# A change to a kernel

A Trainium2 kernel in raw Bass. Each change is traced through the code before it is run; then its result is given, and at the end why.

## The inputs

From the reference program:

~~~python
D_MODEL = 1024
BATCH = 1
SEQ = 256
DEPTH = 2
DEC_BATCH = 8
DEC_SEQ = 1
PAST_LEN = 256
PAGE_SIZE = 128
N_HEADS = 16
HEAD_DIM = D_MODEL // N_HEADS
MOBA_BLOCK = 256
MOBA_TOPK = 3
QUERY_CHUNK = 64
CONV_WIDTH = 31
D_FF = 2816
N_EXPERTS = 8
MOE_TOPK = 2
D_FF_EXPERT = 3584
EXPERT_GROUP = 128
N_ATTN_LAYERS = (DEPTH + 1) // 2
N_CONV_LAYERS = DEPTH // 2
LN_EPS = 1e-5
DEEPNORM_ALPHA = (2 * DEPTH) ** 0.25
DEEPNORM_BETA = (8 * DEPTH) ** -0.25
kernel_name = 'moba_conformer_moe_decoder_step'
~~~

The reference program's inputs, by name, type and shape:

~~~text
x_prompt: float32 [1, 256, 1024]
x_sample: float32 [8, 1, 1024]
cache_k: float32 [1, 20, 128, 16, 64]
cache_v: float32 [1, 20, 128, 16, 64]
state_conv: float32 [1, 8, 30, 1024]
page_table: int32 [8, 2]
c_prompt: float32 [1, 1024]
c_sample: float32 [8, 1024]
ada_w: float32 [2, 1024, 6144]
ada_b: float32 [2, 6144]
ln_g: float32 [2, 2, 1024]
ln_b: float32 [2, 2, 1024]
attn_w_qkv: float32 [1, 1024, 3072]
attn_w_o: float32 [1, 1024, 1024]
conv_w_pw1: float32 [1, 1024, 2048]
conv_b_pw1: float32 [1, 2048]
conv_w_dw: float32 [1, 31, 1024]
conv_b_dw: float32 [1, 1024]
conv_ln_g: float32 [1, 1024]
conv_ln_b: float32 [1, 1024]
conv_w_pw2: float32 [1, 1024, 1024]
conv_b_pw2: float32 [1, 1024]
ffn_w1: float32 [1, 1024, 2816]
ffn_w3: float32 [1, 1024, 2816]
ffn_w2: float32 [1, 2816, 1024]
moe_w_router: float32 [1, 1024, 8]
moe_b_router: float32 [1, 8]
moe_w1: float32 [1, 8, 1024, 3584]
moe_w3: float32 [1, 8, 1024, 3584]
moe_w2: float32 [1, 8, 3584, 1024]
~~~

## The kernel

This version passes the check below. Parts that the changes do not touch are left out, as marked.

~~~python
from contextlib import ExitStack
import concourse.bass as bass
from concourse import mybir
F32 = mybir.dt.float32
F32R = mybir.dt.float32r
I32 = mybir.dt.int32
U32 = mybir.dt.uint32
ALU = mybir.AluOpType
ACT = mybir.ActivationFunctionType
AX = mybir.AxisListType
P = 128
D = 1024
KC = D // P
TP = 256
NS = 8
T = TP + NS
TILES = ((0, 128), (128, 128), (256, NS))
H, HD = 16, 64
PAST = 256
PAGES = PAST // P
CW = 31
FF = 2816
FM = FF // P
NE = 8
# ... lines 25 to 32 stand in the diff
RING = 7
SLOTW = 2048
UNITS = 2
UW = SLOTW // UNITS
SPLITS = 4
AHEAD = SPLITS // UNITS
TURN = 2
PARTS = 4
NBANK = 6
PRM_LNG, PRM_LNB, PRM_PW1, PRM_BDW, PRM_CLG, PRM_CLB, PRM_PW2, PRM_DW = 96, 128, 160, 176, 184, 192, 200, 256
CHUNKS = ((0, 2), (2, 2), (4, 2), (6, 1))
NCH = len(CHUNKS)
WBUF = 3
def expert_slots():
    slots = []
    for p in range(NCH + 1):
        if p < NCH:
            slots += [("w1", p, i) for i in range(2 * CHUNKS[p][1])]
            slots += [("w3", p, i) for i in range(2 * CHUNKS[p][1])]
        if p:
            slots += [("w2", p - 1, i) for i in range(2 * CHUNKS[p - 1][1])]
    return slots
EXPERT_SLOTS = expert_slots()
ES = len(EXPERT_SLOTS)
LAST_W1 = [EXPERT_SLOTS.index(("w1", p, 2 * CHUNKS[p][1] - 1)) for p in range(NCH)]
LAST_W3 = [EXPERT_SLOTS.index(("w3", p, 2 * CHUNKS[p][1] - 1)) for p in range(NCH)]
TURN_AT = [n + 2 for n in LAST_W3]
TURN_HALVES = {n + b: (p, b) for p, n in enumerate(TURN_AT[:-1]) for b in range(2)}
Y_AT = (2, 5)
GATE_AT, GATE_ROWS_AT, NEXT_AT = 10, 24, 24
X_SMALL_AT, X_LARGE_AT, X_BIG_AT = (35, 36), (33, 36), (32, 34, 36, 38)
BIG = (208, 176)
WIDE = max(BIG)
SLOT_ROWS = BIG + (P,) + 4 * (SMALL,)
SLOTS = len(SLOT_ROWS)
SEQUENCE = (("small", 0), ("big", 0), ("small", 1), ("big", 1), ("small", 2), ("large", 0), ("small", 3), ("small", 4))
FIXED = len(SEQUENCE)
MAX_LOOPED = 5
SLOT_OF = {("big", b): b for b in range(len(BIG))}
SLOT_OF["large", 0] = len(BIG)
SLOT_OF.update({("small", q): len(BIG) + q for q in range(1, 5)})
GROUPS = FE // 256
BEHIND = 2
def second_rows(b):
    n = BIG[b] - P
    return 2 * n if n <= SMALL else n
def big_slots():
    slots = []
    for j in range(GROUPS + BEHIND):
        if j < GROUPS:
            slots += [("w1", j), ("w3", j)]
        if j >= BEHIND:
            slots.append(("w2", j - BEHIND))
    return slots
BIG_SLOTS = big_slots()
assert len(BIG_SLOTS) == ES
Y_BIG_AT = (1, 3)
BIG_GATE_AT, BIG_NEXT_AT, BIG_SCALE_AT = 10, 13, 16
TAIL = ES - BEHIND - 1
def build(nc, x_prompt, x_sample, cache_k, cache_v, state_conv, page_table, c_prompt, c_sample,
          ada_w, ada_b, ln_g, ln_b, attn_w_qkv, attn_w_o, conv_w_pw1, conv_b_pw1, conv_w_dw,
          conv_b_dw, conv_ln_g, conv_ln_b, conv_w_pw2, conv_b_pw2, ffn_w1, ffn_w3, ffn_w2,
          moe_w_router, moe_b_router, moe_w1, moe_w3, moe_w2,
          y_prompt, y_sample, nk_prompt, nv_prompt, nk_sample, nv_sample, nc_prompt, nc_sample):
    ctx = ExitStack()
    with ctx:
        def sb(name, shape, dt=F32, at=ctx):
            return at.enter_context(nc.sbuf_tensor(name, shape, dt))
        sems = {}
        def ev(name):
            if name not in sems:
                sems[name] = ctx.enter_context(nc.semaphore(name))
            return sems[name]
        ring = sb("ring", [P, RING, SLOTW])
        xT = sb("xT", [P, KC, T])
        hT = sb("hT", [P, KC, T])
        h_hi = sb("h_hi", [P, KC, T], F32R)
        h_lo = sb("h_lo", [P, KC, T], F32R)
        w_hi_all = sb("w_hi", [P, WBUF * SLOTW + KC * NS], F32R)
        w_lo_all = sb("w_lo", [P, WBUF * SLOTW + KC * NS], F32R)
# ... lines 113 to 116 left out
        prm = sb("prm", [P, 512])
# ... lines 118 to 120 left out
        mean_w = sb("mean_w", [P, P])
        before = sb("before", [P, P])
        iota_e = sb("iota_e", [P, NE])
        iota_place = sb("iota_place", [P, LIST])
        eps_t = sb("eps_t", [P, 1])
        roots = sb("roots", [P, 2 * T])
        std, rstd = roots[:, 0:T], roots[:, T:2 * T]
        warm = sb("warm", [P, 1])
        t8 = sb("t8", [P, KC, NS])
        fuse_a = sb("fuse_a", [P, KC, 9])
        fuse_b = sb("fuse_b", [P, KC, 9])
        wr = sb("wr", [P, KC, NE])
        br = sb("br", [1, NE])
        pages_sb = sb("pages_sb", [1, NS * PAGES], I32)
        arow_sb = sb("arow_sb", [P, 2, 512])
        cT_sb = sb("cT_sb", [P, KC * 32])
        cT = cT_sb[:, :].rearrange("p (c n) -> p c n", n=32)
        fold = sb("fold", [P, 9])[:, :]
        banks = ctx.enter_context(nc.psum_tensor("banks", [P, 8, 512], F32))
        pre = ExitStack()
        arena_w = 14700
        arena = sb("arena", [P, arena_w], at=pre)
        def carve(start):
            at = [start]
            def take(n, parts=P):
                a = at[0]
                at[0] += n
                assert at[0] <= arena_end, at[0]
                return arena[0:parts, a:a + n]
            return take
        arow = [arow_sb[:, i, :] for i in range(2)] + [arena[:, arena_w - (i + 1) * 512:arena_w - i * 512] for i in range(2)]
        arena_end = arena_w - 2 * 512
        A = carve(0)
        qkT = A(2 * KC * T).rearrange("p (c t) -> p c t", t=T)
        v_tok = A(2 * D).rearrange("p (i n) -> p i n", i=2)
        v_s = A(D, NS)
        kx = A(2 * D)
        kx_tok = kx.rearrange("p (i n) -> p i n", i=2)
        kx_s = A(D)
        scT = A(2 * P).rearrange("p (g r) -> p g r", g=2)
        S_p = A(2 * 384).rearrange("p (i n) -> p i n", i=2)
        P_p = A(2 * 384).rearrange("p (i n) -> p i n", i=2)
        pt_flat = A(2 * 384)
        PT_p = pt_flat.rearrange("p (i n) -> p i n", i=2)
        dist_p = A(384)
        dist_s = A(PAST)
        e16 = A(16)
        e8 = A(NS)
        e8T = rstd[0:NS, 0:P]
        slope8 = A(H)
        slope8_c = A(1)
        st_p = A(16)
        ss = A(H, NS)
        t16 = A(H)
        s_self = A(8)
        diag = std[:, P:2 * P]
        PD = std[0:NS, 0:P]
        r_off = 2 * KC * T + 2 * D + D + 2 * D + D + 2 * P + 4 * 384
        rows = arena[:, r_off:r_off + 512].rearrange("p (i n) -> p i n", i=4)
        c_off = 2 * KC * T + 2 * D + D + 2 * D + D + 2 * P
        c_rows = arena[0:9, c_off:c_off + D]
        zflat = zT[:, :, :].rearrange("p c t -> p (c t)")
        q_s = zflat[0:NS, 0:D]
        prod = zflat[:, D:2 * D].rearrange("p (g n) -> p g n", g=2)
        own_pv = zflat[:, 0:D]
        S_s, P_s = zflat[:, D:D + PAST], zflat[:, D + PAST:D + 2 * PAST]
        PT_s = zflat[:, D + 2 * PAST:D + 2 * PAST + PAGES * NS * 32].rearrange("p (g q e r) -> p g q e r", g=PAGES, q=4, e=2)
        sq = arena[:, 0:KC * T].rearrange("p (c t) -> p c t", t=T)
        B = carve(0)
        sg = B(2 * T).rearrange("p (i t) -> p i t", i=2)
        gm = B(2 * T).rearrange("p (i t) -> p i t", i=2)
        C = carve(0)
        st_rows = C(2 * D).rearrange("p (i n) -> p i n", i=2)
        _ = C(KC * T - 2 * D)
        up = C(KC * (CW - 1 + TP)).rearrange("p (c t) -> p c t", c=KC)
        us = C(KC * NS * CW).rearrange("p (c n j) -> p c n j", c=KC, n=NS)
        ydw = C(KC * T).rearrange("p (c t) -> p c t", t=T)
        sgc = C(2 * T).rearrange("p (i t) -> p i t", i=2)
        us_prod = C(NS * CW).rearrange("p (n j) -> p n j", n=NS)
        tmp_c = C(T)
        dw_diag = C(DIAGS * P).rearrange("p (i n) -> p i n", i=DIAGS)
        u_p = C(D, CW - 1)
        u_s = C(D, NS)
        pre.close()
        ffn = ExitStack()
        sb("norm_and_gate_rows", [P, KC * T], at=ffn)
        g_hi_f = sb("g_hi_f", [P, FM, T], F32R, at=ffn)
        g_lo_f = sb("g_lo_f", [P, FM, T], F32R, at=ffn)
        ffn.close()
        moe = ExitStack()
        x_s = sb("x_s", [P, KC, 2, SMALL], F32R, at=moe)
        x_all = sb("x_all", [P, KC * 2 * WIDE], F32R, at=moe)
        x_m = x_all[:, 0:2 * KC * P].rearrange("p (s k n) -> p s k n", s=2, k=KC)
        x_big = [x_all[:, 0:KC * 2 * w].rearrange("p (k n) -> p k n", k=KC) for w in BIG]
        g_buf = sb("g_buf", [P, 2, SLOTW], F32R, at=moe)
        h_rows = sb("h_rows", [P, 2, 1024], at=moe)
        g_cols = roots[:, 0:512]
        sel_s = sb("sel_s", [P, 3, SMALL], F32R, at=moe)
        sel_m = sb("sel_m", [P, 3, WIDE], F32R, at=moe)
        joint = cT_sb[:, 0:SMALL]
        iota_twice = cT_sb[:, SMALL:SMALL + P]
        iota_slot = sb("iota_slot", [P, WIDE], at=moe)
        slot_key = sb("slot_key", [P, NE], at=moe)
        slot_top = sb("slot_top", [P, 8], at=moe)
        slot_oh = sb("slot_oh", [P, SLOTS, NE], at=moe)
        slot_rank = sb("slot_rank", [P, SLOTS, 3], at=moe)
        slot_gate = sb("slot_gate", [P, SLOTS, 3], at=moe)
        slot_id = sb("slot_id", [P, SLOTS], at=moe)
        slot_e = sb("slot_e", [P, SLOTS], I32, at=moe)
        slot_rows = sb("slot_rows", [P, SLOTS], at=moe)
        taken_off = sb("taken_off", [P, NE], at=moe)
        logit = sb("logit", [P, 3, NE], at=moe)
        top = sb("top", [P, 3, 8], at=moe)
        topi = sb("topi", [P, 3, 8], U32, at=moe)
        topf = sb("topf", [P, 3, 2], at=moe)
        dif = sb("dif", [P, 3], at=moe)
        edif = sb("edif", [P, 3], at=moe)
        gts = sb("gts", [P, 3, 2], at=moe)
        oh = sb("oh", [P, 2, 3, NE], at=moe)
        sel = sb("sel", [P, 3, NE], at=moe)
        rank_w = sb("rank_w", [P, 3, NE], at=moe)
        gate_w = sb("gate_w", [P, 3, NE], at=moe)
        rank_c = sb("rank_c", [P, 3], at=moe)
        rank_m = sb("rank_m", [P, 3], at=moe)
        gate_c = sb("gate_c", [P, 3], at=moe)
        cnt = sb("cnt", [P, NE], at=moe)
        listed = sb("listed", [P, NE], at=moe)
        scan = sb("scan", [P, 2, 2 * NE], at=moe)
        place = sb("place", [P, NE], at=moe)
        rows_flat = h_rows[:, :, :].rearrange("p b n -> p (b n)")
        scratch = arow_sb[:, :, :].rearrange("p i n -> p (i n)")
        rank_terms, gate_terms = (scratch[:, i * SLOTS * 3 * NE:(i + 1) * SLOTS * 3 * NE].rearrange("p (r i e) -> p r i e", r=SLOTS, i=3) for i in range(2))
        id_terms = scratch[:, 384:384 + SLOTS * NE].rearrange("p (r e) -> p r e", r=SLOTS)
        off_terms = scratch[:, 448:448 + SLOTS * NE].rearrange("p (e r) -> p e r", e=NE)
        at_place, at_value = (scratch[:, 512 + i * 64:512 + i * 64 + LIST * NE].rearrange("p (i e) -> p i e", i=LIST) for i in range(2))
        n_items = sb("n_items", [P, 4], I32, at=moe)
        expert_of = sb("expert_of", [P, LIST], I32, at=moe)
        list_f = sb("list_f", [P, LIST], at=moe)
        h_tok_hi = [h_hi[:, :, :].rearrange("p c t -> p (c t)")[:, i * D:(i + 1) * D] for i in range(2)]
        h_tok_lo = [h_lo[:, :, :].rearrange("p c t -> p (c t)")[:, i * D:(i + 1) * D] for i in range(2)]
        h_tok_hi.append(sb("h_tok_hi2", [P, D], F32R, at=moe)[:, :])
        h_tok_lo.append(sb("h_tok_lo2", [P, D], F32R, at=moe)[:, :])
        hflat = hT[:, :, :].rearrange("p c t -> p (c t)")
        out_sb = hflat[:, 0:D]
        gsel_t = hflat[:, D:D + 384].rearrange("p (i n) -> p i n", i=3)
        gs = hflat[:, D + 384:D + 384 + T]
        gs_second = hflat[:, D + 384 + T:D + 384 + 2 * T]
        out_second = arow_sb[:, :, :].rearrange("p i n -> p (i n)")
        big_part = [rows_flat[:, 2 * WIDE * i:2 * WIDE * (i + 1)] for i in range(4)]
        gsel_second = rows_flat[:, 8 * WIDE:8 * WIDE + 3 * 96].rearrange("p (i n) -> p i n", i=3)
        g_flat = g_buf[:, :, :].rearrange("p b n -> p (b n)")
        y_rows = [ring[:, i, 0:D] for i in range(3)]
        moe.close()
        stream = []
        w_qkv, w_o = attn_w_qkv[0], attn_w_o[0]
        def block(name, w, c0, k0=0, kn=KC, split=True):
            src = w[k0 * P:(k0 + kn) * P, c0:c0 + 256].rearrange("(k p) n -> p k n", p=P)
            stream.append((name, [(0, kn * 256, kn, src, None)], "split" if split else "pe"))
        def ada(layer, j):
            for half in range(2):
                src = ada_w[layer][half * 512:(half + 1) * 512, j * 512:(j + 1) * 512].rearrange("(k p) n -> p k n", p=P)
                stream.append((("ada", layer, j, half), [(0, SLOTW, 4, src, None)], "pe"))
        def pages(name, cache, n, consumer):
            stream.append((name, [(g * D, D, 1, cache, (n, g)) for g in range(PAGES)], consumer))
        fillers = [(0, j) for j in range(4, 12)] + [(1, j) for j in range(12)]
        beside_norm = [fillers[KC + 4 * i:KC + 4 * i + 4] for i in range(3)]
# ... lines 287 to 333 left out
        index = {s[0]: n for n, s in enumerate(stream)}
# ... lines 335 to 337 left out
        split_no = {name: q for q, name in enumerate(splits)}
        used = {}
        freed = {}
        for n, (_n, loads, _who) in enumerate(stream):
# ... lines 342 to 375 left out
        def sequence(small, big, large):
            v = 0
            for w, (kind, i) in enumerate(SEQUENCE):
# ... lines 379 to 403 left out
        class Steps:
# ... lines 405 to 416 left out
            def reach(self, behind):
                self.eng.wait_ge(self.sem, self.n[id(self.sem)] - behind)
# ... lines 419 to 426 left out
        def _(pe):
# ... lines 428 to 444 left out
            def dense(slots, x_hi, x_lo, behind=None):
                for s in slots:
                    wait_split(s)
                    for m in range(2):
                        bk = group((s, m))
                        for k in range(KC):
                            hi, lo = halves(s, k, m)
                            for i, (w, x) in enumerate(((hi, x_hi), (hi, x_lo), (lo, x_hi))):
# ... lines 453 to 551 left out
            for k in range(KC):
                bk = group(("xT", k))
                for i, (t0, tn) in enumerate(TILES):
# ... lines 555 to 558 left out
            bk = group("prm")
            for i, r in enumerate((128, 80, 128, 120)):
# ... lines 561 to 693 left out
            for cb in range(4):
                two = [group(("f2", cb, m)) for m in range(2)]
                for kb in range(3):
# ... lines 697 to 700 left out
                    for m in range(2):
                        for k in range(min(KC, FM - kb * KC)):
                            hi, lo = halves(name, k, m)
                            g = kb * KC + k
                            for i, (w, x) in enumerate(((hi, g_hi_f), (hi, g_lo_f), (lo, g_hi_f))):
# ... lines 706 to 717 left out
            def taps(c):
                pe.wait_ge(ev("u_chunk_ready"), c // 2 + 1)
                bk = group(("taps", c))
                for i in range(PE_TAPS):
                    pe.wait_ge(ev("diag_ready"), c * PE_TAPS + i + 1)
                    j = CW - PE_TAPS + i
                    mm = pe.matmul(bk[:, 0:TP], dw_diag[:, (c * PE_TAPS + i) % DIAGS, :], up[:, c, j:j + TP],
                                   start=(i == 0), stop=(i == PE_TAPS - 1))
                    if i < PE_TAPS - 1:
# ... lines 727 to 748 left out
            for c in range(KC - 2):
                mean_chunk(2, ydw, c)
            def turn_u():
                pe.wait_ge(ev("u_ready"), 1)
                turn("u_p", lambda c: up[:, c, TP:TP + CW - 1], CW - 1, 2)
                turn("u_s", lambda c: us[:, c, :, CW - 1], NS, 2)
            norm(2, ydw, sq, beside=beside_norm[2], between=turn_u)
# ... lines 756 to 765 left out
            for i, (t0, tn) in enumerate(TILES):
# ... lines 767 to 770 left out
            for i, (t0, tn) in enumerate(TILES):
# ... lines 772 to 774 left out
            for i, (t0, tn) in enumerate(TILES):
# ... lines 776 to 778 left out
            for i, (t0, tn) in enumerate(TILES):
# ... lines 780 to 783 left out
            def gather(width, chunks, at, sel):
                for k in chunks:
                    for s, h in enumerate((h_tok_hi, h_tok_lo)):
# ... lines 787 to 872 left out
            def unit(w, v, n, x_passes, g_passes):
# ... lines 874 to 877 left out
                if kind == "w2":
# ... lines 879 to 881 left out
                    for t in (2 * part, 2 * part + 1):
                        for b in range(2):
                            c = slice((t % 2) * 1024 + b * 512, (t % 2) * 1024 + (b + 1) * 512)
                            for i, (g, y) in enumerate(g_passes(p, t, hi[:, c], lo[:, c])):
# ... lines 886 to 888 left out
                else:
# ... lines 890 to 892 left out
                    for kk in range(each):
                        k = each * part + kk
                        for b in range(wide):
                            c = slice(kk * width + b * 512, kk * width + (b + 1) * 512)
                            for i, (x, y) in enumerate(x_passes(k, hi[:, c], lo[:, c])):
# ... lines 898 to 963 left out
            def big_unit(b, w, n):
# ... lines 965 to 969 left out
                if kind == "w2":
# ... lines 971 to 974 left out
                    def rows_of_first(t, h):
                        c = slice(t * D + h * 512, t * D + (h + 1) * 512)
                        first, first_low = g[:, t, 0:P], g[:, t, 2 * width - P:2 * width]
                        for i, (x, y) in enumerate(((first, hi), (first, lo), (first_low, hi))):
# ... lines 979 to 981 left out
                    def rows_of_second(t, h):
# ... lines 983 to 989 left out
                        for i, (x, y) in enumerate(passes):
# ... lines 991 to 1040 left out
            for half in range(2):
                pe.wait_ge(ev("y_ready"), half + 1)
                for i, (t0, tn) in enumerate(TILES):
# ... lines 1044 to 1048 left out
        def _(act):
# ... lines 1050 to 1098 left out
            def affine(n, g, b):
                act.wait_ge(ev("z_rooted"), n + 1)
                for c in range(KC):
                    act.activation(xT[:, c, :], zT[:, c, :], ACT.Identity, bias=prm[:, b + c:b + c + 1],
                                   scale=prm[:, g + c:g + c + 1]).then_inc(ev("affine_ready"), 1)
# ... lines 1104 to 1118 left out
            def exps(c):
                for hh in range(2):
                    act.wait_ge(ev("scores_ready"), 2 * c + hh + 1)
                    for i, cols in enumerate((slice(0, P), slice(P, 384))):
# ... lines 1123 to 1183 left out
            def diagonals(n0, n1):
                for n in range(n0, n1):
                    c, i = divmod(n, PE_TAPS)
                    if n >= DIAGS:
                        cc, ii = divmod(n - DIAGS, PE_TAPS)
                        if ii == PE_TAPS - 1:
                            act.wait_ge(psum_filled, where[("taps", cc)] + 1)
                        else:
                            act.wait_ge(ev("diag_used"), cc * (PE_TAPS - 1) + ii + 1)
                    j = CW - PE_TAPS + i
                    act.activation(dw_diag[:, n % DIAGS, :], ident[:, :], ACT.Copy,
                                   scale=prm[:, PRM_DW + j * KC + c:PRM_DW + j * KC + c + 1]).then_inc(ev("diag_ready"), 1)
            for m in range(KC):
# ... lines 1197 to 1200 left out
                act.activation(sgc[:, m % 2, :], bk[:, 0:T], ACT.Sigmoid,
                               bias=prm[:, PRM_PW1 + KC + m:PRM_PW1 + KC + m + 1]).then_inc(ev("sigmoid_ready"), 1)
                if m % 2:
# ... lines 1204 to 1207 left out
                    if m > 1:
                        diagonals((m - 3) * PE_TAPS + DIAGS, (m - 1) * PE_TAPS)
                    diagonals((m - 1) * PE_TAPS, (m - 1) * PE_TAPS + DIAGS)
            diagonals((KC - 2) * PE_TAPS + DIAGS, KC * PE_TAPS)
            affine(1, PRM_LNG + KC, PRM_LNB + KC)
            norm(2, ydw, sq)
# ... lines 1214 to 1217 left out
            for p in range(4):
                act.wait_ge(ev("conv_normed"), p + 1)
                for c in (2 * p, 2 * p + 1):
                    act.activation(hT[:, c, :], ydw[:, c, :], ACT.Silu, scale=prm[:, PRM_CLG + c:PRM_CLG + c + 1],
                                   bias=prm[:, PRM_CLB + c:PRM_CLB + c + 1]).then_inc(ev("conv_silu_ready"), 1)
# ... lines 1223 to 1238 left out
            for i, (t0, tn) in enumerate(TILES):
# ... lines 1240 to 1272 left out
            def small(q, w, v, before, after):
                for n in range(ES):
# ... lines 1275 to 1281 left out
                    for p, (j, wide) in enumerate(CHUNKS):
# ... lines 1283 to 1298 left out
            def large(d, w, v, looped, before=None, after=None):
# ... lines 1300 to 1302 left out
                for n in range(ES):
# ... lines 1304 to 1307 left out
                    for p, (j, wide) in enumerate(CHUNKS):
# ... lines 1309 to 1335 left out
            for half in range(2):
                for i, (t0, tn) in enumerate(TILES):
                    act.copy(y_rows[i][0:tn, half * 512:(half + 1) * 512], see(("y", half, i))[0:tn, :]).then_inc(ev("y_tok_ready"), 1)
        @block_.vector
        def _(dve):
# ... lines 1341 to 1356 left out
            def ada_turn():
# ... lines 1358 to 1360 left out
                bias = prm[:, layer * 48 + 4 * j:layer * 48 + 4 * j + 4].unsqueeze(2).to_broadcast([P, 4, 9])
# ... lines 1362 to 1403 left out
            def fuse(g, b, layer, k):
                scale, shift = (adaT[:, layer, kk * KC:(kk + 1) * KC, :] for kk in (k + 1, k))
                settle()
                for out, v in ((fuse_a, g), (fuse_b, b)):
                    step(dve.tensor_tensor(out[:, :, :], scale, prm[:, v:v + KC].unsqueeze(2).to_broadcast([P, KC, 9]), ALU.mult))
# ... lines 1409 to 1483 left out
            def affine(z, g, b):
                for c in range(KC):
                    step(dve.tensor_scalar(xT[:, c, :], z[:, c, :], prm[:, g + c:g + c + 1], prm[:, b + c:b + c + 1],
# ... lines 1487 to 1496 left out
            bk = take("prm")
            step(dve.tensor_copy(prm[:, 0:208], bk[:, 0:208]))
            drained(dve.tensor_copy(prm[:, 256:504], bk[:, 256:504]))
# ... lines 1500 to 1544 left out
            def scores(c):
                for hh in range(2):
# ... lines 1547 to 1550 left out
                    for i, cols in enumerate((slice(0, P), slice(P, 384))):
# ... lines 1552 to 1569 left out
            def normalise(c):
                for hh in range(2):
# ... lines 1572 to 1574 left out
                    for i, cols in enumerate((slice(0, P), slice(P, 384))):
# ... lines 1576 to 1668 left out
            drained(dve.tensor_tensor(attn_lo[:, :, TP:T], bk, attn_hi[:, :, TP:T].bitcast(F32), ALU.subtract))
            announce("attn_ready")
            residual_start()
            fuse(PRM_LNG, PRM_LNB, 0, 3)
            for c in range(KC):
                residual_chunk(0, 2, c, take((("wo", c // 2), c % 2)), drained)
                if c % 2 and c < KC - 1:
                    split_behind(("wo", c // 2))
            norm_stream(0, zT[:, :, :], "ffn_x", ("wo", 3), beside_norm[0])
            dve.wait_ge(ev("kv_stored"), 64)
            for m in range(FM):
                f1, f3 = ("f1", m // 2), ("f3", m // 2)
                if m % 2 == 0:
                    take((f1, 0))
                    take((f1, 1))
                    split_behind(f1)
                bk = take((f3, m % 2))
                dve.wait_ge(ev("silu_ready"), m + 1)
                if m >= 2:
                    dve.wait_ge(ev("gm_hi_ready"), m - 1)
                step(dve.tensor_tensor(gm[:, m % 2, :], sg[:, m % 2, :], bk[:, 0:T], ALU.mult), ev("gm_ready"))
                if m % 2:
                    step.add(psum_drained, 4)
                    split_behind(f3)
                    for mm in (m - 1, m):
                        dve.wait_ge(ev("gm_hi_ready"), mm + 1)
                        step(dve.tensor_tensor(g_lo_f[:, mm, :], gm[:, mm % 2, :], g_hi_f[:, mm, :].bitcast(F32), ALU.subtract))
                    announce("g_pairs_ready")
                if m == 1:
                    ada_row_kept(*beside_norm[0][3])
                    while pending:
                        ada_turn()
                if m == 3:
                    z_rooted(zT)
            dve.wait_ge(ev("affine_ready"), KC)
            residual_start()
            fuse(PRM_LNG + KC, PRM_LNB + KC, 1, 0)
            for cb in range(4):
                for kb in range(2):
                    split_behind(("f2", cb, kb))
                for m in range(2):
                    residual_chunk(0, 5, 2 * cb + m, take(("f2", cb, m)), drained)
                if cb < 3:
                    split_behind(("f2", cb, 2))
            norm_stream(1, zT[:, :, :], "conv_x", ("f2", 3, 2), beside_norm[1])
            z_rooted(zT)
            step(dve.memset(up[:, :, 0:CW - 1], 0.0))
            def w_dw(j, c):
                return prm[:, PRM_DW + j * KC + c:PRM_DW + j * KC + c + 1]
            def tap(j, c):
                ins = dve.scalar_tensor_tensor(ydw[:, c, 0:TP], up[:, c, j:j + TP], w_dw(j, c), ydw[:, c, 0:TP], ALU.mult, ALU.add)
                step(ins)
            def join(c0):
                for c in (c0, c0 + 1):
                    bk = take(("taps", c))
                    drained(dve.tensor_tensor(ydw[:, c, 0:TP], ydw[:, c, 0:TP], bk[:, 0:TP], ALU.add))
                settle()
                for c in (c0, c0 + 1):
                    step(dve.tensor_scalar(ydw[:, c, TP:T], t8[:, c, :], prm[:, PRM_BDW + c:PRM_BDW + c + 1], None, ALU.add),
                         ev("ln_chunk_ready"))
            for j in range(4):
                pair = (2 * j, 2 * j + 1)
                ba = [take((("p1", j), m)) for m in range(2)]
                for m in range(2):
                    take((("p1g", j), m))
                    c = 2 * j + m
                    dve.wait_ge(ev("sigmoid_ready"), c + 1)
                    bias = prm[:, PRM_PW1 + c:PRM_PW1 + c + 1]
                    step(dve.scalar_tensor_tensor(up[:, c, CW - 1:CW - 1 + TP], ba[m][:, 0:TP], bias, sgc[:, m, 0:TP], ALU.add, ALU.mult))
                    step(dve.scalar_tensor_tensor(us[:, c, :, CW - 1], ba[m][:, TP:T], bias, sgc[:, m, TP:T], ALU.add, ALU.mult))
                step.add(psum_drained, 4)
                dve.sem_inc(ev("u_chunk_ready"), 1)
                split_behind(("p1", j))
                split_behind(("p1g", j))
                if j == 0:
                    ada_row_kept(*beside_norm[1][3])
                    for k in range(KC):
                        bk = take(("stT", k))
                        drained(dve.tensor_copy(us[:, k, :, 0:CW - 1], bk[:, 0:240].rearrange("p (n j) -> p n j", n=NS)))
                    while pending:
# ... lines 1749 to 1764 stand in the diff
                    join(2 * j - 2)
            join(KC - 2)
            announce("u_ready")
            centre(2, ydw)
            for half in range(2):
                bk = take(("u_p", half))
                drained(dve.tensor_copy(u_p[:, half * 512:(half + 1) * 512], bk[0:CW - 1, :]))
            for half in range(2):
                bk = take(("u_s", half))
                drained(dve.tensor_copy(u_s[:, half * 512:(half + 1) * 512], bk[0:NS, :]))
            announce("u_tok_ready")
            root(2)
            for p in range(4):
                c = slice(2 * p, 2 * p + 2)
                step(dve.tensor_tensor(ydw[:, c, :], ydw[:, c, :], rstd[:, :].unsqueeze(1).to_broadcast([P, 2, T]), ALU.mult), ev("conv_normed"))
            announce("ln_done")
            for p in range(4):
                c = slice(2 * p, 2 * p + 2)
                dve.wait_ge(ev("p2_x_hi_ready"), p + 1)
                step(dve.tensor_tensor(h_lo[:, c, :], hT[:, c, :], h_hi[:, c, :].bitcast(F32), ALU.subtract), ev("p2_x_lo_ready"))
            for f in beside_norm[2][:3]:
                ada_row_kept(*f)
            dve.wait_ge(ev("affine_ready"), 2 * KC)
            residual_start()
            for c in range(KC):
                bk = take((("p2", c // 2), c % 2))
                drained(dve.tensor_scalar(tmp_c, bk[:, 0:T], prm[:, PRM_PW2 + c:PRM_PW2 + c + 1], None, ALU.add))
                settle()
                residual_chunk(1, 2, c, tmp_c, step)
                if c == 1:
                    ada_row_kept(*beside_norm[2][3])
                    while pending:
                        ada_turn()
                    fuse(PRM_LNG + 2 * KC, PRM_LNB + 2 * KC, 1, 3)
                if c % 2:
                    split_behind(("p2", c // 2))
            norm_modulate(3, zT[:, :, :], PRM_LNG + 2 * KC, PRM_LNB + 2 * KC)
            def lower(w, n):
                dve.wait_ge(ev("moe_hi_ready"), ES * w + n + 1)
                hi, lo = w_unit(n)
                dve.tensor_tensor(lo, ring[:, pos_of(n), :], hi.bitcast(F32), ALU.subtract).then_inc(ev("moe_lo_ready"), 1)
            dve.wait_ge(ev("u_stored"), 32)
            step(dve.memset(logit[:, :, :], 0.0))
            step(dve.memset(rank_w[:, :, :], -1.0))
            step(dve.memset(gate_w[:, :, :], 0.0))
            step(dve.memset(scan[:, :, :], 0.0))
            settle()
            bk = take("logits")
            for i, (t0, tn) in enumerate(TILES):
                (drained if i == 2 else step)(dve.tensor_copy(logit[0:tn, i, :], bk[0:tn, 8 * i:8 * i + 8]))
            settle()
            for i in range(3):
                step(dve.max(top[:, i, :], logit[:, i, :]))
            settle()
            for i in range(3):
                step(dve.max_index(topi[:, i, :], top[:, i, :], logit[:, i, :]))
            step(dve.tensor_tensor(dif[:, :], top[:, :, 1], top[:, :, 0], ALU.subtract))
            announce("top_ready")
            step(dve.tensor_copy(topf[:, :, :], topi[:, :, 0:2]))
            settle()
            for k in range(2):
                for i in range(3):
                    step(dve.tensor_scalar(oh[:, k, i, :], iota_e[:, :], topf[:, i, k:k + 1], None, ALU.is_equal))
            settle()
            step(dve.tensor_tensor(sel[:, :, :], oh[:, 0, :, :], oh[:, 1, :, :], ALU.add))
            announce("selected_ready")
            dve.wait_ge(ev("gate_exps_ready"), 1)
            step(dve.tensor_scalar(dif[:, :], edif[:, :], 1.0, None, ALU.add))
            settle()
            step(dve.reciprocal(gts[:, :, 0], dif[:, :]))
            settle()
            step(dve.tensor_tensor(gts[:, :, 1], edif[:, :], gts[:, :, 0], ALU.mult))
            settle()
            for i in range(3):
                step(dve.tensor_scalar(gate_w[:, i, 0:NE], oh[:, 0, i, :], gts[:, i, 0:1], None, ALU.mult))
            settle()
            for i in range(3):
                step(dve.scalar_tensor_tensor(gate_w[:, i, 0:NE], oh[:, 1, i, :], gts[:, i, 1:2], gate_w[:, i, 0:NE],
                                              ALU.mult, ALU.add))
            for i, (t0, tn) in enumerate(TILES):
# ... lines 1845 to 1850 left out
            for i, (t0, tn) in enumerate(TILES):
# ... lines 1852 to 1854 left out
            for i, (t0, tn) in enumerate(TILES):
# ... lines 1856 to 1995 left out
            def small(q, w, v, before, after):
                for n in range(ES):
# ... lines 1998 to 2025 left out
                    for p, (j, wide) in enumerate(CHUNKS):
# ... lines 2027 to 2036 left out
            def large(d, w, v, looped, before=None, after=None):
                if looped:
                    select_looped(d)
                for n in range(ES):
# ... lines 2041 to 2053 left out
                    for p, (j, wide) in enumerate(CHUNKS):
# ... lines 2055 to 2101 left out
            for half in range(2):
# ... lines 2103 to 2105 left out
                for c in range(4 * half, 4 * half + 4):
                    g, b = PRM_LNG + 3 * KC + c, PRM_LNB + 3 * KC + c
                    step(dve.tensor_scalar(xT[:, c, :], zT[:, c, :], prm[:, g:g + 1], prm[:, b:b + 1], ALU.mult, ALU.add))
                announce("y_ready")
        @block_.sync
        def _(sp):
# ... lines 2112 to 2146 left out
            for n, (_name, loads, _who) in enumerate(stream):
# ... lines 2148 to 2199 left out
                    ring_free(NPRE + s)
                    expert_load(0, s)
                else:
                    expert(0, 0, s)
            sp.wait_ge(ev("moe_list_ready"), 1)
            for w, item in enumerate(SEQUENCE):
                if w == 0:
                    continue
                slot = SLOT_OF[item]
                e = sp.value_load(slot_e[0:1, slot:slot + 1], min_val=0, max_val=NE - 1)
                for s in range(ES):
                    if item[0] == "big":
                        big_expert(e, w, s)
                    else:
                        expert(e, w, s)
            n_large = sp.value_load(n_items[0:1, 1:2], min_val=0, max_val=MAX_LOOPED)
            with sp.Fori(0, MAX_LOOPED) as d:
                with sp.If(n_large > d):
                    e = sp.value_load(expert_of[0:1, bass.ds(d, 1)], min_val=0, max_val=NE - 1)
                    for s in range(ES):
                        expert(e, d + FIXED, s)
                sp.nop()
            for half in range(2):
                cols = slice(half * 512, (half + 1) * 512)
                for i, (t0, tn) in enumerate(TILES):
                    sp.wait_ge(ev("y_tok_ready"), 3 * half + i + 1)
                    dst = y_prompt[0, t0:t0 + tn, cols] if i < 2 else y_sample[:, 0, cols]
                    sp.dma_start(dst, y_rows[i][0:tn, cols]).then_inc(ev("y_stored"), 16)
            sp.wait_ge(ev("y_stored"), 16 * 6)
        @block_.gpsimd
        def _(pool):
            step = Steps(pool, ev("pool_step"))
            def do(ins):
                step(ins)
                step.settle()
            do(pool.memset(ident[:, :], 0.0))
            do(pool.affine_select(out=ident[:, :], in_=ident[:, :], compare_op=ALU.not_equal, fill=1.0,
                                  base=0, pattern=[[-1, P]], channel_multiplier=1))
            pool.sem_inc(ev("ident_ready"), 1)
            do(pool.memset(ones[:, :], 1.0))
            do(pool.memset(mean_w[:, :], 1.0 / D))
            do(pool.memset(before[:, :], 1.0))
            do(pool.affine_select(out=before[:, :], in_=before[:, :], compare_op=ALU.is_gt, fill=0.0,
                                  base=0, pattern=[[1, P]], channel_multiplier=-1))
            do(pool.iota(iota_e[:, :], pattern=[[1, NE]], base=0, channel_multiplier=0, allow_small_or_imprecise_dtypes=True))
            do(pool.iota(iota_place[:, :], pattern=[[1, LIST]], base=0, channel_multiplier=0, allow_small_or_imprecise_dtypes=True))
            do(pool.memset(eps_t[:, :], EPS))
            for q0, kn, at in ((0, P, 0), (P, TP, P)):
                d = dist_p[:, at:at + kn]
                do(pool.iota(d, pattern=[[1, kn]], base=-q0, channel_multiplier=-1, allow_small_or_imprecise_dtypes=True))
                do(pool.affine_select(out=d, in_=d, compare_op=ALU.is_ge, fill=MASKED, base=q0, pattern=[[-1, kn]],
                                      channel_multiplier=1))
            do(pool.iota(dist_s, pattern=[[1, PAST]], base=-PAST, channel_multiplier=0, allow_small_or_imprecise_dtypes=True))
            do(pool.memset(e16, 0.0))
            for n in range(NS):
                do(pool.affine_select(out=e16, in_=e16, compare_op=ALU.not_equal, fill=1.0, base=-H * n,
                                      pattern=[[-1, H]], channel_multiplier=1))
            do(pool.memset(fold, 0.0))
            for n in range(4):
                do(pool.affine_select(out=fold, in_=fold, compare_op=ALU.not_equal, fill=1.0, base=-32 * n,
                                      pattern=[[-1, 9]], channel_multiplier=1))
            for m, pattern, mult in ((e8, [[-H, NS]], 1), (e8T, [[1, P]], -H)):
                do(pool.memset(m, 1.0))
                do(pool.affine_select(out=m, in_=m, compare_op=ALU.is_ge, fill=0.0, base=0, pattern=pattern,
                                      channel_multiplier=mult))
                do(pool.affine_select(out=m, in_=m, compare_op=ALU.is_ge, fill=0.0, base=H - 1,
                                      pattern=[[-pattern[0][0], pattern[0][1]]], channel_multiplier=-mult))
            for h in range(H):
                do(pool.memset(slope8[:, h:h + 1], 8.0 * 2.0 ** (-8.0 * (h + 1) / H)))
            pool.sem_inc(ev("constants_ready"), 1)
            def store(dst, src, name="kv_stored"):
                pool.dma_start(dst, src).then_inc(ev(name), 16)
            pool.wait_ge(ev("v_ready"), 1)
            store(nv_prompt[0, 0].rearrange("(i p) h d -> p i (h d)", p=P), v_tok)
            store(nv_sample[0, :, 0].rearrange("n h d -> n (h d)"), v_s)
            pool.wait_ge(ev("k_ready"), 1)
            store(nk_prompt[0, 0].rearrange("(i p) h d -> p i (h d)", p=P), kx_tok)
            store(nk_sample[0, :, 0].rearrange("n h d -> n (h d)"), kx_s[0:NS, :])
            store(nc_sample[0, :, 0:CW - 2, :], state_conv[0, :, 1:CW - 1, :], "state_stored")
            pool.wait_ge(ev("ln_done"), 2)
# ... lines 2280 to 2285 stand in the diff
            pool.wait_ge(ev("ln_done"), 4)
            pool.wait_ge(ev("u_stored"), 32)
            do(pool.memset(h_tok_hi[2].bitcast(F32), 0.0))
            do(pool.memset(h_tok_lo[2].bitcast(F32), 0.0))
            pool.sem_inc(ev("h_tok_zeroed"), 1)
            pool.memset(zT[:, :, :], 0.0).then_inc(ev("moe_y_zeroed"), 1)
            do(pool.memset(joint[:, :], 0.0))
            for n in range(2):
                do(pool.affine_select(out=joint[:, :], in_=joint[:, :], compare_op=ALU.not_equal, fill=1.0, base=-SMALL * n,
                                      pattern=[[-1, SMALL]], channel_multiplier=1))
            do(pool.iota(iota_slot[:, :], pattern=[[1, WIDE]], base=0, channel_multiplier=0, allow_small_or_imprecise_dtypes=True))
            do(pool.iota(iota_twice[:, :], pattern=[[0, 2], [1, SMALL]], base=0, channel_multiplier=0, allow_small_or_imprecise_dtypes=True))
            for r, rows in enumerate(SLOT_ROWS):
                do(pool.memset(slot_rows[:, r:r + 1], float(rows)))
            pool.sem_inc(ev("moe_constants_ready"), 1)
            pool.wait_ge(ev("state_stored"), 16)
            pool.wait_ge(ev("kv_stored"), 64)
_INS = ['x_prompt', 'x_sample', 'cache_k', 'cache_v', 'state_conv', 'page_table', 'c_prompt', 'c_sample',
        'ada_w', 'ada_b', 'ln_g', 'ln_b', 'attn_w_qkv', 'attn_w_o', 'conv_w_pw1', 'conv_b_pw1', 'conv_w_dw',
        'conv_b_dw', 'conv_ln_g', 'conv_ln_b', 'conv_w_pw2', 'conv_b_pw2', 'ffn_w1', 'ffn_w3', 'ffn_w2',
        'moe_w_router', 'moe_b_router', 'moe_w1', 'moe_w3', 'moe_w2']
_OUTS = [((1, TP, D), 'float32'), ((NS, 1, D), 'float32'),
         ((1, 1, TP, H, HD), 'float32'), ((1, 1, TP, H, HD), 'float32'),
         ((1, NS, 1, H, HD), 'float32'), ((1, NS, 1, H, HD), 'float32'),
         ((1, 1, CW - 1, D), 'float32'), ((1, NS, CW - 1, D), 'float32')]
def kernel(**inputs):
    import numpy as _np
    import concourse.bacc as _bacc
    from concourse import mybir as _mybir
    from concourse.bass_utils import run_bass_kernel_spmd as _run
    nc = _bacc.Bacc("TRN2", target_bir_lowering=False, num_devices=1, dynamic_dma_scratch_size=4096)
    arrays, args = {}, []
    for name in _INS:
        a = _np.ascontiguousarray(inputs[name])
        arrays[f"in_{name}_dram"] = a
        args.append(nc.dram_tensor(f"in_{name}_dram", a.shape, _mybir.dt.from_np(a.dtype), kind="ExternalInput").ap())
    for i, (shape, dtype) in enumerate(_OUTS):
        dt = _mybir.dt.from_np(_np.dtype(dtype))
        args.append(nc.dram_tensor(f"out_{i}_dram", shape, dt, kind="ExternalOutput").ap())
    build(nc, *args)
    r = _run(nc, [arrays], core_ids=[0])
    return tuple(r.results[0][f"out_{i}_dram"] for i in range(len(_OUTS)))
~~~

## The check

Each version is built for the chip and then run in the instruction-level simulator with its race detector on. The run must end, and the outputs must be finite and agree with the reference within bounds. A version can fail by a data race, a semaphore race, a deadlock, NaN or inf, wrong values, a read of memory that it has not written, or a refusal by the build. The simulator fills memory that was never written with NaN and refuses most reads of bytes that still belong to an earlier tile. The race detector takes semaphore waits and drains, with what follows from them, as order. Queue order serves between TensorE's matmuls and transposes, except in the row-tile case below; on another engine it does not order a compute instruction's write after an earlier compute instruction's read, whatever the distance. It also counts as data races, when nothing orders them, two engines on one PSUM bank and 32-partition quadrant, reads included; two matmuls from different row tiles of one tiling mode into one bank and quadrant; and two Pool instructions in which different Q7 cores both read or both write the same 16 partitions, the cores being counted from each operand's start partition. A wait on an engine's compute instruction covers its earlier compute instructions. Most reads of SBUF or PSUM bytes last written under another tensor's name are refused, padding included.

## Change 1, to the kernel above

~~~diff
--- before.py
+++ after.py
@@ -25,8 +25,9 @@
 FE = 3584
 SMALL = 64
 LIST = NE
-PE_TAPS = 13
-DIAGS = 12
+PE_TAPS = 11
+DIAGS = 10
+POOL_TAPS = 5
 ALPHA = float(4.0 ** 0.25)
 EPS = 1e-5
 MASKED = -1e30
@@ -1749,16 +1750,17 @@
                         ada_turn()
                     settle()
                 for c in pair:
-                    b_dw = prm[:, PRM_BDW + c:PRM_BDW + c + 1]
                     taps = prm[:, PRM_DW + c:PRM_DW + c + (CW - 1) * KC + 1:KC].unsqueeze(1).to_broadcast([P, NS, CW])
                     step(dve.tensor_tensor(us_prod, us[:, c, :, :], taps, ALU.mult))
-                    step(dve.tensor_scalar(ydw[:, c, 0:TP], up[:, c, 0:TP], w_dw(0, c), b_dw, ALU.mult, ALU.add))
                     settle()
                     step(dve.tensor_reduce(t8[:, c, :], us_prod, AX.X, ALU.add))
                     settle()
-                for i in range(1, CW - PE_TAPS):
-                    for c in pair:
-                        step.reach(1)
+                for i in range(POOL_TAPS, CW - PE_TAPS):
+                    for m, c in enumerate(pair):
+                        if i == POOL_TAPS:
+                            dve.wait_ge(ev("pool_taps"), 2 * POOL_TAPS * j + 2 * POOL_TAPS - 1 + m)
+                        else:
+                            step.reach(1)
                         tap(i, c)
                 settle()
                 if j:
@@ -2280,6 +2282,18 @@
             for i in range(2):
                 pool.dma_start(st_rows[0:120, i, :], state_conv[0].rearrange("n j d -> (n j) d")[120 * i:120 * (i + 1), :])\
                     .then_inc(ev("state_loaded"), 16)
+            for j in range(4):
+                pool.wait_ge(ev("u_chunk_ready"), j + 1)
+                for i in range(POOL_TAPS):
+                    for c in (2 * j, 2 * j + 1):
+                        w = prm[:, PRM_DW + i * KC + c:PRM_DW + i * KC + c + 1]
+                        if i:
+                            pool.wait_ge(ev("pool_taps"), POOL_TAPS * 2 * j + 2 * i - 1 + c % 2)
+                            pool.scalar_tensor_tensor(ydw[:, c, 0:TP], up[:, c, i:i + TP], w, ydw[:, c, 0:TP], ALU.mult, ALU.add)\
+                                .then_inc(ev("pool_taps"), 1)
+                        else:
+                            pool.tensor_scalar(ydw[:, c, 0:TP], up[:, c, 0:TP], w, prm[:, PRM_BDW + c:PRM_BDW + c + 1], ALU.mult, ALU.add)\
+                                .then_inc(ev("pool_taps"), 1)
             pool.wait_ge(ev("u_tok_ready"), 1)
             store(nc_prompt[0, 0], u_p, "u_stored")
             store(nc_sample[0, :, CW - 2, :], u_s, "u_stored")
~~~

### Trace

1. The hunks in order.
   - Constants: PE_TAPS 13 to 11, DIAGS 12 to 10, new POOL_TAPS = 5. These size `dw_diag` (`C(DIAGS * P)`), the `taps` loop on the tensor queue, `diagonals` on the scalar queue, and the vector tap range.
   - Vector, conv chunk loop: the `b_dw` name and the first-tap `tensor_scalar` into `ydw[:, c, 0:TP]` go. Taps 1 to 17 become taps 5 to 19, with a wait on `pool_taps` at i = 5 in place of `step.reach(1)`.
   - Pool: after the `state_loaded` DMAs, a loop over j, i, c computes taps 0 to 4 into `ydw`, incrementing `pool_taps`.

2. Tap coverage. CW = 31. Pool covers 0..4, vector `range(5, 20)` covers 5..19, and the tensor queue has j = CW - PE_TAPS + i = 20..30. That is 5 + 15 + 11 = 31 taps, each once. The bias enters through the Pool's first instruction, and `join` adds the PE bank. The sum is complete.

3. `pool_taps` counts. Each j issues 10 increments, in the order i, then c even, c odd. Instruction number (1-based) for (j, i, m) is 10j + 2i + m + 1. The predecessor (j, i-1, m) is number 10j + 2i - 1 + m. The Pool wait is `POOL_TAPS * 2 * j + 2 * i - 1 + c % 2`, and c % 2 = m.
   - j=0, i=1, c=0 waits for 1, the number of (0,0,0). c=1 waits for 2.
   - j=1, i=2, c=3 waits for 10+4-1+1 = 14; the predecessor (1,1,1) is 10+2+1+1 = 14.
   - j=3, i=4, c=7 waits for 30+8-1+1 = 38; (3,3,1) is 30+6+2 = 38.
   No wait exceeds what earlier Pool instructions post.

4. Vector wait: `2 * POOL_TAPS * j + 2 * POOL_TAPS - 1 + m` gives j=0: 9 and 10; j=3: 39 and 40. The last Pool write for (j,4,m) is number 10j + 8 + m + 1 = 10j+9+m. They match.

5. Could a count be met by a different increment, with the Pool's instructions finishing out of order? All increments come from one engine; the Trainium skill says ScalarE, VectorE and GpSimdE queues are strict FIFO, and an instruction completes when all eight cores are done. Per Q7 core the work is FIFO, so an instruction's join cannot precede an earlier instruction's join. The count therefore identifies the instruction, and the check says a wait on an engine's compute instruction covers its earlier compute instructions.

6. Pool-to-Pool accesses. Consecutive instructions write different chunks c, and the same-chunk read-after-write has its wait. All operands start at partition 0 over 128 partitions, so core k handles its own 16 partitions in each; no two different cores touch the same partitions. `ydw` is under its own carve of `arena`, not a fresh name.

7. Legality. GpSimd has no PSUM; operands are `ydw`, `up`, `prm`, all SBUF. The scalar operands are [P,1] slices. Is `scalar_tensor_tensor` accepted on `pool`? The vector queue uses the same form. The GPSIMD page of the Trainium skill lists common operations including elementwise TENSOR_TENSOR, and does not list this one as excluded. Nothing printed refuses it; this remains a residual doubt.

8. Inputs of the Pool taps. `prm` was written by vector early with `step` and `drained`; `up[:, c, CW-1:]` by vector before `step.add(psum_drained, 4)` and `dve.sem_inc(ev("u_chunk_ready"), 1)`. Is the sem_inc ordered after those writes? The tensor queue already reads `up` on `wait_ge(u_chunk_ready, c // 2 + 1)`; the same increment is used. A bare sequencer increment would be early, but `step.add(psum_drained, 4)` precedes it; the helper's body is left out. As an added reader at the same gate, Pool needs nothing more than the tensor queue needs: j+1 for c = 2j, 2j+1 equals c//2+1. The left pad `up[:, :, 0:CW-1]` is memset by vector in a `step` before, on the same queue and read by PE taps only from column 20; for c, PE reads columns 20..285, thus including pad columns 20..29. Pool reads 0..259. Both touch the memset bytes under the same gate.

9. First write of `ydw`. The arena region previously held other carves. `ydw` starts at 2112 + 8*286 = ... KC*T = 2112; up 2288, to 4400; us 8*8*31 = 1984, to 6384; ydw 6384..8496. Under carve A: qkT 0..4224, v_tok to 6272, v_s to 7296, kx to 9344. So `ydw` covers `v_tok` end, `v_s` and part of `kx`, whose bytes Pool DMAs store under `kv_stored`. Formerly the vector wrote `ydw` after `dve.wait_ge(ev("kv_stored"), 64)`. Now Pool writes after `u_chunk_ready`, raised by the vector after that wait, so the DMA reads are ordered transitively. Readers on PE of v and kx finish before later matmuls; vector's u_chunk_ready follows its takes of p1g banks, which PE filled after those.

10. Other occupants of the bytes: the FFN allocations reuse the arena: `norm_and_gate_rows` is 2112 words, then `g_hi_f` 22*264 = 5808 to 7920, `g_lo_f` to 13728. So `ydw` 6384..8496 overlaps g_hi and g_lo, read by f2 matmuls; the p1 matmuls come later on PE and the bank takes order that. Vector's g_lo_f writes precede in its queue, with `announce`, and the u_chunk increment follows. ACT writes of g_hi were awaited by vector and PE. Closed.

11. Is a "read of bytes last written under another tensor's name" possible? Every `ydw[:, c, 0:TP]` byte is written by tap 0 before tap 1 reads it; columns TP:T are written in `join`. `centre` comes after the joins. Fine.

12. Removed vector instruction and neighbours. In the removed loop the first `step.reach(1)` for tap 1 also ordered behind prior steps. Now at i = 5, m = 0 only the semaphore is awaited. Its operands are `up`, `prm`, `ydw`, and vector wrote `up` before several `settle()`s in the pair loop. At i = 6, m = 0: `step.reach(1)` waits until all but one step are complete; the previous step is (5,1), so (5,0) is complete. Same spacing as before. `settle` after the loop precedes the join.

13. `us_prod` is rewritten for the second c after settle following the reduce; the last settle remains. Closed.

14. Diagonals with the new numbers. DIAGS = 10, PE_TAPS = 11. For n >= 10, `divmod(n-10, 11)`: n=10 gives cc=0, ii=0, waiting for `diag_used` 1; n=20 gives ii=10, the psum_filled branch; n=21 gives (1,0), waiting cc*10+0+1 = 11. PE increments diag_used presumably on i < 10, ten per chunk, matching. Schedule on ACT: m=1: diagonals(0,10), no waits. m=3: diagonals(2*11... ) (m-3)*11+10 = 10 to 22, then 22 to 32. m=5: 32..44, 44..54. m=7: 54..66, 66..76. End: 6*11+10 = 76..88. Contiguous. Does n=31 at m=3 need chunk 1's taps, n-10 = 21 = (1,10)->ii: 21 = 1*11+10, psum_filled for taps 1? 31-10 = 21, yes.

15. Is that a deadlock? Previously with 13 and 12: the m=3 range ended at 26+12 = 38, n=37 needs 25 = (1,12), the last tap of chunk 1. Same dependency: DIAGS = PE_TAPS - 1 in both. The waits stand at equivalent positions.

16. Pool progress. Pool is blocked in this loop until u_chunk_ready 4, before `u_tok_ready`. Vector reaches chunk j increment before waiting on Pool's 10j+9, and Pool needs only that increment and `ln_done` 2, its existing earlier wait. Could `ln_done` 2 be late? The vector's norm_stream(1) precedes this loop, so its announcement precedes. The state_loaded DMAs fire earlier, and the stT take follows. No cycle.

17. Pool writing chunk pair j against others. Vector's `join(2j-2)` touches the previous pair; mean_chunk on PE reads after `ln_chunk_ready`. `sq` lies at 0..2112. Vector's two-port lock with GpSimd costs time only. Arena size shrinks with DIAGS; `tmp_c` and others shift consistently before it.

18. Weighing. Riskiest is Pool's first write into `ydw` over old arena bytes; `pool.wait_ge(ev("u_chunk_ready"), j + 1)` closes it through vector's earlier `kv_stored` and bank waits. The handoff count 10j+9+m closes the return. Residual: acceptance of the fused operation on Pool. Forecast: it passes.

Verdict before the run: it passes the check (chance of passing: 77 in 100).

### Result

The version was refused by the build.

~~~text
ValueError: I-19995: Engine Pool is invalid for TensorScalarPtr instruction. Must be DVE. A scalar_tensor_tensor runs only on the Vector engine (DVE), and the compiler refuses the program. Use nc.vector.scalar_tensor_tensor
  line 2339, in kernel: build(nc, *args)
  line 2231, in build: @block_.gpsimd
  line 2292, in _: pool.scalar_tensor_tensor(ydw[:, c, 0:TP], up[:, c, i:i + TP], w, ydw[:, c, 0:TP], ALU.mult, ALU.add)\
~~~

## Trying a fix

The build refuses `scalar_tensor_tensor` on the Pool queue: it becomes a TensorScalarPtr instruction that only the Vector engine may run. Line 2292 is that call, added by the change. Steps 7 and 18 left its acceptance as a doubt. At j = 0 the loop first issued the two i = 0 `tensor_scalar` calls, and neither was refused; the first call at i = 1 was. No other printed Pool line uses the fused form. A repair can supply the multiply and the add as two permitted Pool instructions: a `tensor_scalar` product into scratch, then a `tensor_tensor` add. With the existing waits, scratch needs one row of TP words per chunk of the pair, a wait or an explicit drain between product and add, and no reuse before the earlier add has finished. Moving taps 1 to 4 back to another engine would undo the change.

~~~diff
--- before.py
+++ after.py
@@ -203,4 +203,5 @@
         u_p = C(D, CW - 1)
         u_s = C(D, NS)
+        pool_prod = C(2 * TP).rearrange("p (m n) -> p m n", m=2)
         pre.close()
         ffn = ExitStack()
@@ -2290,5 +2291,8 @@
                         if i:
                             pool.wait_ge(ev("pool_taps"), POOL_TAPS * 2 * j + 2 * i - 1 + c % 2)
-                            pool.scalar_tensor_tensor(ydw[:, c, 0:TP], up[:, c, i:i + TP], w, ydw[:, c, 0:TP], ALU.mult, ALU.add)\
+                            pool.tensor_scalar(pool_prod[:, c % 2, :], up[:, c, i:i + TP], w, None, ALU.mult)\
+                                .then_inc(ev("pool_products"), 1)
+                            pool.wait_ge(ev("pool_products"), (POOL_TAPS - 1) * 2 * j + 2 * i - 1 + c % 2)
+                            pool.tensor_tensor(ydw[:, c, 0:TP], ydw[:, c, 0:TP], pool_prod[:, c % 2, :], ALU.add)\
                                 .then_inc(ev("pool_taps"), 1)
                         else:
~~~

Both Pool forms are ordinary elementwise ones. The carve ends at 12864 + 512 = 13376, below `arena_end` = 13676. Products number 8j + 2i - 1 + m, from 1 to 32; only adds and tap 0 raise `pool_taps`, so its 40 counts stand. The existing wait before each product also protects its scratch row. The new risks are old readers of the scratch bytes, closed by `u_chunk_ready`, and a second fault in the handoff that the build refusal hid. Chance of passing: 82 in 100.

The patched version passed the check.

The pass confirms that Pool takes a `tensor_scalar` with a `[P, 1]` operand and a `tensor_tensor` in place of the fused call; the patched version was not run on a chip. It cures the fault for the check and keeps all five Pool taps. That `u_chunk_ready` comes after the old readers of the scratch bytes rests in part on helper bodies that are left out; the race detector reported nothing there. It gives up 512 arena words, adds 32 Pool instructions, and makes each add wait before the pair's next product is issued; both products could come first.

## Why change 1 failed

The deciding rule comes from the build's message: a scalar_tensor_tensor runs only on the Vector engine. Before the change, every printed `scalar_tensor_tensor` stood on `dve`, which kept these taps legal. The refusal concerns the fused operation and not a per-partition scalar on Pool, since the patched version keeps `pool.tensor_scalar` with the same operand `w`.

On a chip. The build refuses this version, so no program exists and nothing reaches a chip.

The trace in hindsight. Step 7 went wrong. It asked "Is `scalar_tensor_tensor` accepted on `pool`?" and answered with "The vector queue uses the same form" and "Nothing printed refuses it". Use on another engine shows nothing about Pool, and a list that omits an operation does not admit it. The step also misstates that list: the common operations on the GPSIMD page of the Trainium skill are DMA, `memset`, `tensor_copy` and the collective trigger, and TENSOR_TENSOR appears elsewhere on the page. In the printed code before the change, the compute calls on `pool` are `memset`, `affine_select` and `iota`. The call was thus new to that engine, and its legality had no support. Step 18 named the right doubt but still forecast a pass.

Two smaller errors stand beside it. Step 9 says `ydw` covers the end of `v_tok`; `v_tok` ends at 6272 and `ydw` starts at 6384, so of those carves only `v_s` and `kx` overlap it. Step 17 says the arena shrinks and `tmp_c` shifts. `arena_w` stays 14700, and `tmp_c` is carved before `dw_diag`; among the printed carves only `u_p` and `u_s` move.

The tap split and the `pool_taps` counts of steps 2 to 4 recount correctly. The refused version never ran, but the patched version keeps those numbers and passed.

To carry over. When work moves from the Vector engine to Pool, check each operation by name for legality on Pool: here a fused scalar_tensor_tensor was refused, while a separate tensor_scalar and tensor_tensor passed.
